# A change to a kernel

A Trainium2 kernel in raw Bass. Each change is traced through the code before it is run; then its result is given, and at the end why.

## The inputs

From the reference program:

~~~python
D_MODEL = 1024
BATCH = 1
SEQ = 256
DEPTH = 2
DEC_BATCH = 1
DEC_SEQ = 64
PAST_LEN = 128
CHUNK = 64
Q_BLOCK = 128
EPS = 1e-6
ROPE_THETA = 10000.0
H_A = 4
DK_A = 48
DV_A = 96
GATE_RANK = 16
GATE_TAU = 16.0
W_B = 256
CONV_W = 3
H_C = 4
D_C = 48
DV_C = 2 * D_C
MIX_WIDTH = H_A * DV_A + W_B + H_C * DV_C
IN_SIZES = (H_A * DK_A, H_A * DK_A, H_A * DV_A, GATE_RANK, H_A * DV_A,
            W_B, W_B, W_B, H_C * 2 * D_C, H_C * 2 * D_C, H_C * DV_C)
N_IN = sum(IN_SIZES)
D_FF = 2816
N_EXPERTS = 8
TOP_K = 2
D_FF_E = 3584
N_DENSE = (DEPTH + 1) // 2
N_MOE = DEPTH // 2
kernel_name = 'hymba_gla_conv_diffattn_streaming_step'
F32 = jnp.float32
_drawn_inputs = setup_inputs
def setup_inputs(seed: int = 0) -> dict:
    key = jax.random.key(seed)
    it = iter(list(jax.random.split(key, 32)))
    def nrm(shape, scale):
        return jax.random.normal(next(it), shape, F32) * scale
    def gain(shape):
        return 1.0 + 0.02 * jax.random.normal(next(it), shape, F32)
    return {
        'x_prompt': nrm((BATCH, SEQ, D_MODEL), 1.0),
        'x_sample': nrm((DEC_BATCH, DEC_SEQ, D_MODEL), 1.0),
        'state_gla': nrm((DEPTH, DEC_BATCH, H_A, DK_A, DV_A), 0.5),
        'state_conv': nrm((DEPTH, DEC_BATCH, CONV_W - 1, W_B), 1.0),
        'cache_k': nrm((DEPTH, DEC_BATCH, PAST_LEN, H_C, 2, D_C), 1.0),
        'cache_v': nrm((DEPTH, DEC_BATCH, PAST_LEN, H_C, DV_C), 1.0),
        'g_mix': gain((DEPTH, D_MODEL)),
        'w_in': nrm((DEPTH, D_MODEL, N_IN), D_MODEL ** -0.5),
        'w_g2': nrm((DEPTH, GATE_RANK, H_A * DK_A), GATE_RANK ** -0.5),
        'b_g2': nrm((DEPTH, H_A * DK_A), 0.1),
        'g_gla': gain((DEPTH, DV_A)),
        'w_conv': nrm((DEPTH, CONV_W, W_B), CONV_W ** -0.5),
        'g_q': gain((DEPTH, D_C)),
        'g_k': gain((DEPTH, D_C)),
        'lambda_q1': nrm((DEPTH, D_C), 0.1),
        'lambda_k1': nrm((DEPTH, D_C), 0.1),
        'lambda_q2': nrm((DEPTH, D_C), 0.1),
        'lambda_k2': nrm((DEPTH, D_C), 0.1),
        'g_sub': gain((DEPTH, DV_C)),
        'w_out': nrm((DEPTH, MIX_WIDTH, D_MODEL), MIX_WIDTH ** -0.5),
        'g_ffn': gain((DEPTH, D_MODEL)),
        'ffn_w_gate': nrm((N_DENSE, D_MODEL, D_FF), D_MODEL ** -0.5),
        'ffn_w_up': nrm((N_DENSE, D_MODEL, D_FF), D_MODEL ** -0.5),
        'ffn_w_down': nrm((N_DENSE, D_FF, D_MODEL), D_FF ** -0.5),
        'w_router': nrm((N_MOE, D_MODEL, N_EXPERTS), D_MODEL ** -0.5),
        'moe_w_gate': nrm((N_MOE, N_EXPERTS, D_MODEL, D_FF_E), D_MODEL ** -0.5),
        'moe_w_up': nrm((N_MOE, N_EXPERTS, D_MODEL, D_FF_E), D_MODEL ** -0.5),
        'moe_w_down': nrm((N_MOE, N_EXPERTS, D_FF_E, D_MODEL), D_FF_E ** -0.5),
    }
def setup_inputs(seed=0):
    import zlib
    import numpy as np
    out = dict(_drawn_inputs(seed))
    spreads = {}
    factors = {'g_gla': 8.863, 'g_sub': 4.133, 'g_ffn': 3.105}
    for name, (base, spread) in spreads.items():
        noise = np.random.default_rng([zlib.crc32(name.encode()), seed]).standard_normal(out[name].shape)
        drawn = base * np.exp(spread * noise) if base else spread * noise
        out[name] = jnp.asarray(drawn.astype(out[name].dtype))
    for name, factor in factors.items():
        out[name] = (out[name] * factor).astype(out[name].dtype)
    return out
~~~

## The kernel

This version passes the check below. Parts that the changes do not touch are left out, as marked.

~~~python
from contextlib import ExitStack
import numpy as np
# ... lines 3 to 8 stand in the diff
ACT = mybir.ActivationFunctionType
AX_X = mybir.AxisListType.X
P = 128
D = 1024
KB = D // P
SEQ, DEC, PAST = 256, 64, 128
T = SEQ + DEC
TILES = [(0, 128), (128, 128), (256, 64)]
NT = len(TILES)
# ... lines 18 to 20 left out
DK = 48
# ... lines 22 to 24 left out
DEPTH = 2
# ... lines 26 to 28 left out
NE = 8
FE = 3584
FC = FE // 512
FEB = FE // P
MAXB = 3
LAM0 = [0.8 - 0.6 * float(np.exp(-0.3 * l)) for l in range(DEPTH)]
# ... lines 35 to 40 left out
for _name, _w in [("ident", 128), ("tri", 128), ("ones", 128), ("scan", T), ("cc", NT * DK), ("ss", NT * DK),
                  ("tok", NT), ("iota8", 8), ("slot", MAXB * P), ("attm", H * CH), ("rowsel", P), ("neg", CH)]:
    CONST[_name] = (_at, _w)
# ... lines 44 to 50 stand in the diff
    UNITS += [("qk", _l), ("bc", _l), ("hb", _l), ("kc", _l), ("qc", _l), ("vc", _l), ("va", _l), ("ra", _l),
              ("wo", _l, 0), ("wo", _l, 1)]
    if _l == 0:
        for _j in range((FB + 3) // 4):
            UNITS += [("g", _j), ("u", _j)]
        UNITS += [("d", _j) for _j in range((FB + 3) // 4)]
# ... lines 57 to 63 stand in the diff
        JOBS_A.append(("xt", i, t))
        JOBS_D.append(("xt", i, t))
JOBS_A += [("par",), ("bcast", 0)]
JOBS_D += [("bcast", 1)]
for _l in range(DEPTH):
# ... lines 69 to 95 left out
class PsumRing:
    def __init__(self, banks, jobs, full, free):
        self.banks, self.full, self.free = banks, full, free
# ... lines 99 to 102 left out
    def begin(self, pe, job):
        n = self.n[job]
        if n >= len(self.banks):
            pe.wait_ge(self.free, n - len(self.banks) + 1)
# ... lines 107 to 110 left out
class Steps:
    def __init__(self, eng, sem):
        self.eng, self.sem, self.n = eng, sem, 0
    def __call__(self, ins):
        ins.then_inc(self.sem, 1)
        self.n += 1
        self.eng.wait_ge(self.sem, self.n)
def build(nc, A, O):
    (y_p, y_s, k_p, v_p, gla_p, conv_p, k_s, v_s, gla_s, conv_s) = O
    hx = nc.dram_tensor("normed_rows", (T, D), F32, kind="Internal").ap()
    ybuf = nc.dram_tensor("expert_rows", (MAXB * NE * P, D), F32, kind="Internal").ap()
    with ExitStack() as ctx:
        def sb(name, shape, dt=F32, stack=ctx):
            return stack.enter_context(nc.sbuf_tensor(name, shape, dt))
        def sem(name):
            return ctx.enter_context(nc.semaphore(name))
        banks = [ctx.enter_context(nc.psum_tensor(f"bank{i}", [P, 512], F32)) for i in range(8)]
        A_full, A_free = sem("A_full"), sem("A_free")
        D_full, D_free = sem("D_full"), sem("D_free")
        S_full, S_free = sem("S_full"), sem("S_free")
        RA_ = PsumRing(banks[0:3], JOBS_A, A_full, A_free)
# ... lines 132 to 140 stand in the diff
        wga = sb("wga", [P, DEPTH, KB, GR])
        wg2 = sb("wg2", [GR, DEPTH, 2, P])
        wr = sb("wr", [P, KB, NE])
        small_ss = sb("small_ss", [P, 18 * DEPTH, 8])
        small_rs = sb("small_rs", [P, 18 * DEPTH, 8])
        half_neg = sb("half_neg", [P, 8])
        zeros = sb("zeros", [P, D])
        CG = sb("CG", [P, DEPTH, 2, NT, DK])
        SG = sb("SG", [P, DEPTH, 2, NT, DK])
        lamt = sb("lamt", [P, 2, DEPTH])
        neglam = sb("neglam", [P, DEPTH])
# ... lines 152 to 154 left out
        ident = C("ident")
        cc = C("cc").rearrange("p (t d) -> p t d", t=NT)
        ssn = C("ss").rearrange("p (t d) -> p t d", t=NT)
        def gcol(norm):
            at = (norm % 2) * 16 + (norm // 2) * 8
            return pcol[:, at:at + 8]
# ... lines 161 to 163 left out
        def bg2(l, pair):
            return pcol[:, 44 + 2 * l + pair:45 + 2 * l + pair]
        bq = bc[:, 0:192].rearrange("p (w l d) -> p w l d", w=2, l=DEPTH)
# ... lines 167 to 182 stand in the diff
        va, vc, sra = ov_(NT, H * DV), ov_(NT, H * DV), ov_(NT, H * DV)
        up, bbs, cbs = ov_(2, T + 4), ov_(2, T), ov_(2, T)
        Yc = sra
        yb = cbs
        gla = mb("gla", [P, 9, 2, T])
# ... lines 188 to 190 left out
        yv = glaf[:, 2 * 2 * T:2 * 2 * T + 2 * (T + 2)].rearrange("p (b n) -> p b n", b=2)
# ... lines 192 to 195 left out
        kdn = mb("kdn", [P, NT, 2, P])
        Ya = mb("Ya", [P, NT, H * DV])
        Yaf = Ya[:].rearrange("p t n -> p (t n)")
        brow, prow = Yaf[0:1, 0:960], Yaf[0:48, 960:960 + P]
        sq = mb("sq", [P, 2, H * DV])
        t1 = mb("t1", [P, 8 * DK])
        t2 = mb("t2", [P, 8 * DK])
        t3 = mb("t3", [P, 8 * DK])
        gaT = t2[0:GR, 0:T]
        pkr = mb("pkr", [P, 8, HW])
        pkT = mb("pkT", [P, H, PAST])
        pv = mb("pv", [P, DEPTH, H * DV])
        att = mb("att", [P, NT, H, CH])
        mx = mb("mx", [P, 2, 2])
        nm = mb("nm", [P, 2, 2])
        sm = mb("sm", [P, 2, 2])
        rc = mb("rc", [P, 2])
        rc2 = mb("rc2", [P, 1])
        S = mb("S", [P, len(CHUNKS) + 1, 2, DV])
        krope = xhat[:, :, 0:512].rearrange("p t (g c) -> p t g c", c=HW)
        qrope = xhat[:, :, 512:1024].rearrange("p t (g c) -> p t g c", c=HW)
        qkp = qrope
        yT = xT
        mix.close()
        ffn = ExitStack()
# ... lines 221 to 226 stand in the diff
        topf = sb("topf", [P, NT, 8])
        oh = sb("oh", [P, NT, 2, NE])
        M = sb("M", [P, NT, NE])
        rank = sb("rank", [P, NT, NE])
        rtmp = sb("rtmp", [P, 2, NE])
        rk2 = sb("rk2", [P, NT, 2])
        ov = sb("ov", [P, 2])
        posf = sb("posf", [P, NT, 2])
        pos = sb("pos", [P, NT, 2], U32)
        gd = sb("gd", [P, NT, 4])
# ... lines 237 to 257 stand in the diff
        xhat_ready = sem("xhat_ready")
        sq_ready = sem("sq_ready")
        ln_ready, d_ready, exps_ready, gk_ready = sem("ln_ready"), sem("d_ready"), sem("exps_ready"), sem("gk_ready")
        rope_ready, att_ready, state_ready, conv_ready = sem("rope_ready"), sem("att_ready"), sem("state_ready"), sem("conv_ready")
        era_ready, ya_ready, yc_ready = sem("era_ready"), sem("ya_ready"), sem("yc_ready")
        nm_ready, am_ready = sem("nm_ready"), sem("am_ready")
        k_out, v_out, st_out, cv_out, y_out = sem("k_out"), sem("v_out"), sem("st_out"), sem("cv_out"), sem("y_out")
# ... lines 265 to 274 stand in the diff
        def ss_count(l, what, t):
            return NS * l + {"kc": 0, "qc": 3, "oa": 6, "oc": 9}[what] + t + 1
        block = ctx.enter_context(nc.Block())
        @block.sync
        def _(sp):
            def cols(w, a, n):
                return w[:, a:a + n].rearrange("(k p) n -> p k n", p=P)
            def source(u):
                kind = u[0]
                if kind in ("g", "u"):
                    w = A["ffn_w_gate" if kind == "g" else "ffn_w_up"]
                    n = min(512, FF - 512 * u[1])
                    return cols(w[0], 512 * u[1], n), (KB, n)
                if kind == "d":
                    n = min(4, FB - 4 * u[1])
                    return A["ffn_w_down"][0, 512 * u[1]:512 * u[1] + P * n, :].rearrange("(b p) n -> p b n", p=P), (n, D)
                if kind == "wo":
                    return A["w_out"][u[1], 512 * u[2]:512 * u[2] + 512, :].rearrange("(b p) n -> p b n", p=P), (4, D)
                a, n = {"qk": (QA, 384), "bc": (BB, 512), "hb": (HB, 256), "kc": (KC, 384), "qc": (QC, 384),
                        "vc": (VC, 384), "va": (VA, 384), "ra": (RA, 384)}[kind]
                return cols(A["w_in"][u[1]], a, n), (KB, n)
            for n, u in enumerate(UNITS):
                src, (b, w) = source(u)
                if n >= RING:
                    sp.wait_ge(unit_used, n - RING + 1)
                sp.dma_start(ring[:, n % RING, 0:b * w].rearrange("p (b n) -> p b n", b=b), src).then_inc(ring_full[n % RING], 16)
            wg_v = A["moe_w_gate"][0].rearrange("e (k p) n -> e p k n", p=P)
# ... lines 302 to 332 stand in the diff
            nc.gpsimd.memset(prow, 0.0).then_inc(prow_zero, 1)
            pool.wait_ge(prow_zero, 1)
            pool.dma_start(prow[0:16, :], A["g_mix"].rearrange("l (k p) -> (l k) p", p=P)).then_inc(prow_in, 16)
# ... lines 336 to 340 left out
            for l in range(DEPTH):
# ... lines 342 to 375 left out
            def keys_and_history_out(l):
                for t in range(NT):
                    pool.wait_ge(rope_ready, 6 * l + t + 1)
                    dst = (k_p[l, 0, P * t:P * t + P] if t < 2 else k_s[l, 0]).rearrange("t h c d -> t (h c) d")
                    pool.dma_start(dst, krope[0:TILES[t][1], t, :, 0:DK]).then_inc(k_out, 16)
                pool.wait_ge(D_free, RD_.emptied(("hb", l, 1)))
                for dst, a in ((conv_p, SEQ), (conv_s, T + 2)):
                    for b in range(2):
                        with nc.allow_non_contiguous_dma(reason="two columns of history"):
                            pool.dma_start(dst[l, 0, :, b * P:b * P + P].rearrange("j p -> p j"), up[:, b, a:a + 2]).then_inc(cv_out, 16)
            def states_out(l):
                pool.wait_ge(D_free, RD_.emptied(("U", l, 4)))
                for dst, c in ((gla_p, 3), (gla_s, 4)):
                    for h in range(2):
                        pool.dma_start(dst[l, 0].rearrange("(r h) d e -> h d r e", h=2)[h], S[HW * h:HW * h + DK, c]).then_inc(st_out, 16)
            for l in range(DEPTH):
# ... lines 392 to 394 left out
                if l:
                    pool.wait_ge(A_free, RA_.emptied(("pk", 0)))
                    pool.wait_ge(st_out, 16 * 4)
                    pool.wait_ge(cv_out, 16 * 4)
# ... lines 399 to 410 left out
            for t, (t0, rows) in enumerate(TILES):
                pool.wait_ge(xhat_ready, 9 + t + 1)
                pool.dma_start(hx[t0:t0 + rows, :], xhat[0:rows, t, :]).then_inc(hx_out, 16)
# ... lines 414 to 417 left out
            def gather():
                pool.indirect_dma_start(out=xg[:], out_offset=None, in_=hx[:, :],
                                        in_offset=bass.IndirectOffsetOnAxis(ap=idc[:, 0:1], axis=0)).then_inc(xg_in, 16)
            nc.gpsimd.tensor_copy(idc[:, 0:1], idx[:, 0:1]).then_inc(idc_ready, 1)
            pool.wait_ge(idc_ready, 1)
            with pool.Fori(0, pairs * 2) as n:
                gather()
                pool.wait_ge(t_full, n * 9 + 2)
                pool.wait_ge(xg_in, n * 16 + 16)
                nc.gpsimd.tensor_copy(idc[:, 0:1], idx[:, bass.ds(n + 1, 1)]).then_inc(idc_ready, 1)
# ... lines 428 to 431 left out
            for t, (t0, rows) in enumerate(TILES):
                for k in range(2):
                    if t:
                        pool.wait_ge(cmb_used, 2 * (t - 1) + k + 1)
                    pool.indirect_dma_start(out=cmb[0:rows, k, :], out_offset=None, in_=ybuf[:, :],
                                            in_offset=bass.IndirectOffsetOnAxis(ap=pos[0:rows, t, k:k + 1], axis=0)).then_inc(cmb_in[k], 16)
        @block.scalar
        def _(act):
# ... lines 440 to 470 left out
            nc.scalar.copy(pcol[:], RA_.bank(("par",))[:, 0:48]).then_inc(A_free, 1)
            act.wait_ge(A_full, RA_.filled(("bcast", 0)))
            nc.scalar.copy(bc[:, 0:480], RA_.bank(("bcast", 0))[:, 0:480]).then_inc(A_free, 1)
# ... lines 474 to 476 left out
            for l in range(DEPTH):
# ... lines 478 to 480 left out
                def copy_a(job, out, in_):
                    act.wait_ge(A_full, RA_.filled(job))
                    nc.scalar.copy(out, in_).then_inc(A_free, 1)
# ... lines 484 to 486 left out
                for t, (t0, rows) in enumerate(TILES):
# ... lines 488 to 490 left out
                    nc.scalar.copy(kr[:, :, t0:t0 + rows], b[:, 2:4, 0:rows]).then_inc(A_free, 1)
# ... lines 492 to 499 left out
                def squares(src, what, t, rows):
# ... lines 501 to 504 left out
                    nc.scalar.activation(sq[0:rows, n % 2, :], src, ACT.Square).then_inc(sq_ready, 1)
# ... lines 506 to 514 left out
                nc.scalar.activation(ed, ed, ACT.Exp, scale=1.0 / 16).then_inc(exps_ready, 1)
# ... lines 516 to 519 left out
                for t, (t0, rows) in enumerate(TILES):
                    if l and t == 0:
                        act.wait_ge(v_out, 16 * 2)
# ... lines 523 to 528 left out
                act.dma_start(v_p[l, 0].rearrange("(t p) h d -> p t (h d)", p=P), vc[:, 0:2]).then_inc(v_out, 16)
                act.dma_start(v_s[l, 0].rearrange("t h d -> t (h d)"), vc[0:DEC, 2]).then_inc(v_out, 16)
                for t, (t0, rows) in enumerate(TILES):
                    act.wait_ge(D_full, RD_.filled(("ra", l, t)))
                    nc.scalar.activation(sra[0:rows, t], RD_.bank(("ra", l, t))[0:rows, 0:384], ACT.Exp, scale=-1.0).then_inc(era_ready, 1)
# ... lines 534 to 536 left out
                for n in range(NT * H + 2):
# ... lines 538 to 548 left out
                    if 1 <= n <= NT * H:
# ... lines 550 to 554 left out
                        if t < 2:
                            nc.scalar.copy(aT[:, m % 2, 0:t + 1, :], b[:, 0:t + 1, :]).then_inc(A_free, 1)
                        else:
                            nc.scalar.copy(aT[:, m % 2, 0, 0:rows], b[:, 0, 0:rows])
                            nc.scalar.copy(aT[0:DEC, m % 2, 1, 0:rows], b[0:DEC, 1, 0:rows]).then_inc(A_free, 1)
# ... lines 560 to 563 left out
                        squares(RD_.bank(("oc", l, t))[0:rows, 0:384], "oc", t, rows)
                for what, b0 in (("ya", 0), ("yc", 5)):
                    for t, (t0, rows) in enumerate(TILES):
                        copy_a((what, l, t), yT[:, b0:b0 + 3, t0:t0 + rows], RA_.bank((what, l, t)).rearrange("p (k n) -> p k n", k=4)[:, 0:3, 0:rows])
                norm_squares(2 * l + 1)
                norm_evacuate(2 * l + 1)
                if l == 0:
                    act.wait_ge(pool_zero, 6)
                    act.dma_start(ybuf[NE * P:, :].rearrange("(n p) d -> p n d", p=P),
                                  zeros[:].unsqueeze(1).to_broadcast([P, (MAXB - 1) * NE, D])).then_inc(ye_out, 16)
                    for f in range(FB):
                        act.wait_ge(A_full, RA_.filled(("g", f)))
                        if f >= 2:
                            act.wait_ge(D_free, RD_.emptied(("u", f - 2)))
                        nc.scalar.activation(sg[:, f % 2], RA_.bank(("g", f))[:, 0:T], ACT.Silu).then_inc(A_free, 1)
            for t, (t0, rows) in enumerate(TILES):
                act.wait_ge(gate_in, t + 1)
                nc.scalar.activation(gd[0:rows, t, 1:2], gd[0:rows, t, 0:1], ACT.Exp).then_inc(gate_out, 1)
            act.nop().then_inc(g_free, 1)
            act.nop().then_inc(y_free, 1)
# ... lines 584 to 619 stand in the diff
                act.wait_ge(cmb_used, 2 * (t + 1))
                act.dma_start(y_p[0, P * t:P * t + P] if t < 2 else y_s[0], x[0:TILES[t][1], t, :]).then_inc(y_out, 16)
            act.wait_ge(y_out, 16 * NT)
            act.wait_ge(k_out, 16 * NT * DEPTH)
            act.wait_ge(v_out, 16 * 2 * DEPTH)
            act.wait_ge(st_out, 16 * 4 * DEPTH)
            act.wait_ge(cv_out, 16 * 4 * DEPTH)
            act.wait_ge(hx_out, 16 * NT)
        @block.vector
        def _(dve):
# ... lines 630 to 636 left out
            lp = t1[:, 0:4 * DK].rearrange("p (v l d) -> p v l d", v=2, l=DEPTH)
# ... lines 638 to 644 left out
            def norm(i):
                for t, (t0, rows) in enumerate(TILES):
                    s = rs_slot(i // 2, "ffn" if i % 2 else "mix", t)
                    dve.wait_ge(rs_ready, s + 1)
                    V.tensor_scalar(xhat[0:rows, t, :], x[0:rows, t, :], small_rs[0:rows, s, 0:1], None, ALU.mult).then_inc(xhat_ready, 1)
                for t, (t0, rows) in enumerate(TILES):
# ... lines 651 to 654 left out
                    V.tensor_tensor(xT[:, 4:8, t0:t0 + rows], RD_.bank(job).rearrange("p (k n) -> p k n", k=4)[:, :, 0:rows],
                                    gcol(i)[:, 4:8].unsqueeze(2).to_broadcast([P, 4, rows]), ALU.mult).then_inc(D_free, 1)
# ... lines 657 to 669 left out
            for l in range(DEPTH):
                norm(2 * l)
                for r in range(2):
                    dve.wait_ge(D_full, RD_.filled(("gl", l, r)))
                    V.tensor_scalar(z[:, r], RD_.bank(("gl", l, r))[:, 0:T], bg2(l, r), None, ALU.add).then_inc(D_free, 1)
                    dve.wait_ge(D_free, RD_.emptied(("gl", l, r)))
                step(V.tensor_scalar(cum, z, 0.0, None, ALU.min))
                for b in range(2):
# ... lines 678 to 684 left out
                    V.tensor_tensor(up[:, b, SEQ + 4:T + 4], hbk[:, SEQ:T], cbs[:, b, SEQ:T], ALU.mult).then_inc(D_free, 1)
# ... lines 686 to 691 left out
                V.tensor_tensor(d1.rearrange("p r (c n) -> p (r c) n", n=CH), c5,
                                c5[:, :, CH // 2 - 1:CH // 2].to_broadcast([P, 10, CH]), ALU.subtract).then_inc(d_ready, 1)
                V.tensor_tensor(ed.rearrange("p r (c n) -> p (r c) n", n=CH),
                                c5[:, :, CH - 1:CH].to_broadcast([P, 10, CH]), c5, ALU.subtract).then_inc(d_ready, 1)
# ... lines 696 to 730 left out
                V.tensor_tensor(yb[:, :, SEQ:T], yv[:, :, SEQ + 2:T + 2], bbs[:, :, SEQ:T], ALU.mult).then_inc(conv_ready, 1)
# ... lines 732 to 742 left out
                for c in range(len(CHUNKS)):
                    dve.wait_ge(D_full, RD_.filled(("U", l, c)))
                    U = RD_.bank(("U", l, c))[:, 0:2 * DV].rearrange("p (r d) -> p r d", r=2)
                    if c == 0:
                        if l:
                            dve.wait_ge(st_out, 16 * 4)
# ... lines 749 to 796 left out
                def add_to_x(job):
                    for t, (t0, rows) in enumerate(TILES):
                        for full, free, R, lo in ((A_full, A_free, RA_, 0), (D_full, D_free, RD_, 512)):
                            dve.wait_ge(full, R.filled(job(t)))
                            xs = x[0:rows, t, lo:lo + 512]
                            V.tensor_tensor(xs, xs, R.bank(job(t))[0:rows, :], ALU.add).then_inc(free, 1)
                add_to_x(lambda t: ("wo", l, t))
                norm(2 * l + 1)
                if l == 0:
                    for f in range(FB):
                        dve.wait_ge(D_full, RD_.filled(("u", f)))
                        dve.wait_ge(A_free, RA_.emptied(("g", f)))
                        V.tensor_tensor(hT[:, f, :], sg[:, f % 2], RD_.bank(("u", f))[:, 0:T], ALU.mult).then_inc(D_free, 1)
                    add_to_x(lambda t: ("dn", t))
            i8 = C("iota8")
            for t, (t0, rows) in enumerate(TILES):
                dve.wait_ge(D_full, RD_.filled(("lg", t)))
                V.tensor_copy(lgs[0:rows, t], RD_.bank(("lg", t))[0:rows, 0:NE]).then_inc(D_free, 1)
# ... lines 815 to 817 left out
                V.tensor_tensor(gd[0:rows, t, 0:1], top[0:rows, t, 1:2], top[0:rows, t, 0:1], ALU.subtract).then_inc(gate_in, 1)
# ... lines 819 to 823 left out
            for t, (t0, rows) in enumerate(TILES):
                dve.wait_ge(D_full, RD_.filled(("rk", t)))
                V.tensor_copy(rank[0:rows, t], RD_.bank(("rk", t))[0:rows, 0:NE]).then_inc(D_free, 1)
# ... lines 827 to 830 left out
            V.tensor_reduce(cntm[0:1, 0:1], RD_.bank(("cnt",))[0:1, 0:NE], AX_X, ALU.max).then_inc(D_free, 1)
# ... lines 832 to 836 left out
            V.tensor_scalar(npair[0:1, 0:1], cntm[0:1, 3:4], float(NE // 2), None, ALU.add).then_inc(pairs_ready, 1)
            step(V.memset(idx[:], 0))
            for e in range(NE):
                if e >= 2:
                    dve.wait_ge(G_used, e - 1)
                for t, (t0, rows) in enumerate(TILES):
                    last = V.tensor_scalar(G[0:rows, e % 2, t], C("slot", rows), rankm[0:rows, t, e:e + 1], None, ALU.is_equal)
                last.then_inc(G_ready, 1)
            dve.wait_ge(D_full, RD_.filled(("idx",)))
            V.tensor_copy(idx[:, 0:MAXB * NE], RD_.bank(("idx",))[:, 0:MAXB * NE]).then_inc(idx_ready, 1)
            for t, (t0, rows) in enumerate(TILES):
# ... lines 848 to 852 left out
                for b in range(1, MAXB):
                    step(V.tensor_scalar(ov[0:rows], rk2[0:rows, t], float(P * b), float(NE * P - P), ALU.is_ge, ALU.mult))
                    step(V.tensor_tensor(posf[0:rows, t], posf[0:rows, t], ov[0:rows], ALU.add))
                V.tensor_copy(pos[0:rows, t], posf[0:rows, t]).then_inc(pos_ready, 1)
                dve.wait_ge(gate_out, t + 1)
                step(V.tensor_scalar(gd[0:rows, t, 0:1], gd[0:rows, t, 1:2], 1.0, None, ALU.add))
# ... lines 859 to 876 stand in the diff
                    xs = x[0:rows, t, :]
                    V.scalar_tensor_tensor(out=xs, in0=cmb[0:rows, k, :], scalar=gd[0:rows, t, 2 + k:3 + k], in1=xs,
# ... lines 879 to 881 left out
        def _(pe):
            TE = nc.tensor
            owed = [0]
            step = Steps(pe, pe_step)
            def issue(ins):
                if owed[0]:
                    ins.then_inc(unit_used, 1)
                    owed[0] -= 1
                return ins
            def mm(out, lhsT, rhs, start, stop):
                return issue(TE.matmul(out, lhsT, rhs, start=start, stop=stop))
            def tr(out, in_, rows):
                return issue(TE.transpose(out, in_, ident[0:rows, 0:rows]))
            def unit(u):
                n = UNIT[u]
                pe.wait_ge(ring_full[n % RING], 16 * (n // RING + 1))
                return ring[:, n % RING, :]
            def done():
                assert owed[0] == 0
                owed[0] = 1
            pe.wait_ge(const_in, 16)
            pe.wait_ge(prow_in, 64)
            tr(RA_.begin(pe, ("par",))[:, 0:48], prow, 48).then_inc(A_full, 1)
            pe.wait_ge(brow_in, 16 * 8)
            for i, (R, full) in enumerate(((RA_, A_full), (RD_, D_full))):
                mm(R.begin(pe, ("bcast", i))[:, 0:480], C("ones", 1), brow[0:1, 480 * i:480 * i + 480], True, True).then_inc(full, 1)
            def norm(i):
                for t, (t0, rows) in enumerate(TILES):
                    pe.wait_ge(xhat_ready, 3 * i + t + 1)
                    for R, full, k0 in ((RA_, A_full, 0), (RD_, D_full, 4)):
# ... lines 912 to 914 left out
                        last.then_inc(full, 1)
# ... lines 916 to 918 left out
            for l in range(DEPTH):
# ... lines 920 to 923 left out
                def features(R, full, job, lhs, rows):
# ... lines 925 to 927 left out
                    last.then_inc(full, 1)
                def tokens(R, full, what):
                    w = unit((what, l))
                    for t, (t0, rows) in enumerate(TILES):
# ... lines 932 to 934 left out
                        last.then_inc(full, 1)
# ... lines 936 to 952 left out
                for r in range(2):
                    pe.wait_ge(A_free, RA_.emptied(("ga", l)))
                    TE.matmul(RD_.begin(pe, ("gl", l, r))[:, 0:T], wg2[:, l, r, :], gaT, start=True, stop=True).then_inc(D_full, 1)
# ... lines 956 to 1069 left out
                def down(job, blocks, lhs, unit_of):
# ... lines 1071 to 1074 left out
                    for b in range(blocks):
                        if b % 4 == 0:
                            w = unit(unit_of(b // 4))
                        for t, (t0, rows) in enumerate(TILES):
                            for i, full in enumerate((A_full, D_full)):
                                o = 1024 * (b % 4) + 512 * i
                                last = mm(bs[t, i][0:rows, :], lhs(b, t0, rows), w[:, o:o + 512], b == 0, b == blocks - 1)
                                if b == blocks - 1:
                                    last.then_inc(full, 1)
# ... lines 1084 to 1107 left out
            for t, (t0, rows) in enumerate(TILES):
                pe.wait_ge(M_ready, t + 1)
                b = RD_.begin(pe, ("rk", t))[0:rows, 0:NE]
                for s in range(t):
                    mm(b, C("ones")[:, 0:rows], M[:, s, :], s == 0, False)
                mm(b, C("tri", rows)[:, 0:rows], M[0:rows, t, :], t == 0, True).then_inc(D_full, 1)
            b = RD_.begin(pe, ("cnt",))[:, 0:NE]
            for t, (t0, rows) in enumerate(TILES):
                last = mm(b, C("ones", rows), M[0:rows, t, :], t == 0, t == NT - 1)
            last.then_inc(D_full, 1)
            b = RD_.begin(pe, ("idx",))
            for e in range(NE):
                pe.wait_ge(G_ready, e + 1)
                for s in range(MAXB):
                    for t, (t0, rows) in enumerate(TILES):
                        last = mm(b[:, NE * s + e:NE * s + e + 1], G[0:rows, e % 2, t, P * s:P * s + P], C("tok", rows)[:, t:t + 1], t == 0, t == NT - 1)
                if e < NE - 1:
                    last.then_inc(G_used, 1)
            last.then_inc(D_full, 1)
            assert owed[0] == 0
            pe.wait_ge(A_free, RA_.count)
            pe.wait_ge(D_free, RD_.count - 1)
            pe.wait_ge(idx_ready, 1)
# ... lines 1131 to 1136 stand in the diff
                        pe.wait_ge(t_free, base + (first + i - 1))
                    for k in range(4):
                        last = tr(tb[(first + i) % 2][:, 128 * k:128 * k + 128], xg[:, 512 * i + 128 * k:512 * i + 128 * k + 128], P)
                    last.then_inc(t_full, 1)
# ... lines 1141 to 1188 stand in the diff
_OUTS = [(1, SEQ, D), (1, DEC, D), (DEPTH, 1, SEQ, H, 2, DK), (DEPTH, 1, SEQ, H, DV), (DEPTH, 1, H, DK, DV), (DEPTH, 1, 2, 256),
         (DEPTH, 1, DEC, H, 2, DK), (DEPTH, 1, DEC, H, DV), (DEPTH, 1, H, DK, DV), (DEPTH, 1, 2, 256)]
def _constants():
# ... lines 1192 to 1196 left out
    at("ident")[:] = np.eye(P)
    at("tri")[:] = p[:, None] < p[None, :]
    at("ones")[:] = 1
    at("scan")[:] = np.arange(T) % CH != 0
    half = DK // 2
    freq = np.float32(10000.0) ** (-np.arange(half, dtype=np.float32) / np.float32(half))
# ... lines 1203 to 1226 left out
~~~

## The check

Each version is built for the chip and then run in the instruction-level simulator with its race detector on. The run must end, and the outputs must be finite and agree with the reference within bounds. A version can fail by a data race, a semaphore race, a deadlock, NaN or inf, wrong values, a read of memory that it has not written, or a refusal by the build. The simulator fills memory that was never written with NaN and refuses most reads of bytes that still belong to an earlier tile. The race detector takes semaphore waits and drains, with what follows from them, as order. Queue order serves between TensorE's matmuls and transposes, except in the row-tile case below; on another engine it does not order a compute instruction's write after an earlier compute instruction's read, whatever the distance. It also counts as data races, when nothing orders them, two engines on one PSUM bank and 32-partition quadrant, reads included; two matmuls from different row tiles of one tiling mode into one bank and quadrant; and two Pool instructions in which different Q7 cores both read or both write the same 16 partitions, the cores being counted from each operand's start partition. A wait on an engine's compute instruction covers its earlier compute instructions. Most reads of SBUF or PSUM bytes last written under another tensor's name are refused, padding included.

## Change 1, to the kernel above

~~~diff
--- before.py
+++ after.py
@@ -3,6 +3,7 @@
 import concourse.bass as bass
 from concourse import mybir
 F32 = mybir.dt.float32
+FR = mybir.dt.float32r
 I32 = mybir.dt.int32
 U32 = mybir.dt.uint32
 ALU = mybir.AluOpType
@@ -44,7 +45,6 @@
     _at += _w
 CONST_W = _at
 RING = 4
-MRING = 6
 SLOT = KB * 512
 UNITS = []
 for _l in range(DEPTH):
@@ -57,7 +57,13 @@
 UNIT = {u: n for n, u in enumerate(UNITS)}
 U0 = len(UNITS)
 UE = 3 * FC
-MSLOT = [(U0 + _i) % RING for _i in range(RING)] + list(range(RING, MRING))
+PIECE = SLOT // 2
+NP = 2 * UE
+PR = 7
+SR = 3
+assert 2 * NP % PR == 0 and 2 * NP % SR == 0 and PR * PIECE <= RING * SLOT
+HT_AT = [4 * _j + 11 for _j in range(FC - 1)] + [4 * FC + 7]
+X_AT = NP - 3
 JOBS_A, JOBS_D, JOBS_S = [], [], []
 def _norm_jobs(i):
     for t in range(NT):
@@ -132,9 +138,7 @@
         RD_ = PsumRing(banks[3:6], JOBS_D, D_full, D_free)
         RS_ = PsumRing(banks[6:8], JOBS_S, S_full, S_free)
         x = sb("x", [P, NT, D])
-        xhat = sb("xhat", [P, NT, D])
-        xT = sb("xT", [P, KB, T])
-        ring = sb("ring", [P, MRING, SLOT])
+        ring = sb("ring", [P, RING, SLOT])
         const = sb("const_sb", [P, CONST_W])
         pcol = sb("pcol", [P, 48])
         bc = sb("bc", [P, 960])
@@ -167,16 +171,19 @@
         bl = bc[:, 192:576].rearrange("p (v l d) -> p v l d", v=4, l=DEPTH)
         bgla = bc[:, 576:768].rearrange("p (l d) -> p l d", l=DEPTH)
         bsub = bc[:, 768:960].rearrange("p (l d) -> p l d", l=DEPTH)
+        front = ExitStack()
+        xhat = sb("xhat", [P, NT, D], F32, front)
+        xT = sb("xT", [P, KB, T], F32, front)
         mix = ExitStack()
         def mb(name, shape, dt=F32):
             return sb(name, shape, dt, mix)
-        over = ring[:, RING:MRING, :].rearrange("p s n -> p (s n)")
+        over = mb("over", [P, 8192])
         taken = [0]
         def ov_(*shape):
             n = int(np.prod(shape))
             a = over[:, taken[0]:taken[0] + n]
             taken[0] += n
-            assert taken[0] <= (MRING - RING) * SLOT
+            assert taken[0] <= 8192
             names = " ".join("abc"[:len(shape)])
             return a.rearrange(f"p ({names}) -> p {names}", **dict(zip("abc", shape)))
         qT, kT = ov_(H, T), ov_(H, T)
@@ -221,6 +228,12 @@
         hT = sb("hT", [P, FB, T], F32, ffn)
         sg = sb("sg", [P, 2, T], F32, ffn)
         ffn.close()
+        front.close()
+        hmT_hi = sb("hmT_hi", [P, FEB, P], FR)
+        ye = sb("ye", [P, D])
+        hm = sb("hm", [P, 2, 512])
+        split_hi = sb("split_hi", [P, SR, PIECE], FR)
+        split_lo = sb("split_lo", [P, SR, PIECE], FR)
         lgs = sb("lgs", [P, NT, NE])
         top = sb("top", [P, NT, 8])
         topi = sb("topi", [P, NT, 8], U32)
@@ -237,21 +250,25 @@
         cntm = sb("cntm", [P, 4])
         npair = sb("npair", [1, 2], I32)
         rankm = sb("rankm", [P, NT, NE])
-        G = sb("G", [P, 2, NT, MAXB * P])
         idx = sb("idx", [P, MAXB * NE + 1], U32)
         idc = sb("idc", [P, 1], U32)
         xg = sb("xg", [P, D])
-        xgT = sb("xgT", [P, KB, P])
+        xgT_hi = sb("xgT_hi", [P, KB, P], FR)
+        xgT_lo = sb("xgT_lo", [P, KB, P], FR)
         hs = sb("hs", [P, 2, 512])
-        hm = sb("hm", [P, 2, 512])
-        hmT = sb("hmT", [P, FEB, P])
-        ye = sb("ye", [P, D])
+        routing = ExitStack()
+        G = sb("G", [P, 2, NT, MAXB * P], F32, routing)
+        routing.close()
+        loop_only = ExitStack()
+        hmT_lo = sb("hmT_lo", [P, FEB, P], FR, loop_only)
+        loop_only.close()
         cmb = sb("cmb", [P, 2, D])
         const_in, prow_in, brow_in, x_in, w_small = sem("const_in"), sem("prow_in"), sem("brow_in"), sem("x_in"), sem("w_small")
         prow_zero, wg2_zero, pool_zero = sem("prow_zero"), sem("wg2_zero"), sem("pool_zero")
         past_in, hist_in, s0_in = sem("past_in"), sem("hist_in"), sem("s0_in")
         ring_full = [sem(f"ring_full{i}") for i in range(RING)]
-        mring_full = [sem(f"mring_full{i}") for i in range(MRING)]
+        piece_full = [sem(f"piece_full{i}") for i in range(PR)]
+        hi_ready, lo_ready, piece_used, th_ready = sem("hi_ready"), sem("lo_ready"), sem("piece_used"), sem("th_ready")
         unit_used = sem("unit_used")
         bcast_ready, tables_ready, lam_exp = sem("bcast_ready"), sem("tables_ready"), sem("lam_exp")
         rows_sq, ss_ready, rs_ready = sem("rows_sq"), sem("ss_ready"), sem("rs_ready")
@@ -265,10 +282,11 @@
         hx_out, gate_in, gate_out, M_ready = sem("hx_out"), sem("gate_in"), sem("gate_out"), sem("M_ready")
         G_ready, G_used, idx_ready, pairs_ready, pos_ready = sem("G_ready"), sem("G_used"), sem("idx_ready"), sem("pairs_ready"), sem("pos_ready")
         idc_ready, xg_in, ye_out, rows_out = sem("idc_ready"), sem("xg_in"), sem("ye_out"), sem("rows_out")
-        g_full, g_free, u_full, u_free = sem("g_full"), sem("g_free"), sem("u_full"), sem("u_free")
+        g_free, u_free = sem("g_free"), sem("u_free")
         t_full, t_free, y_free = sem("t_full"), sem("t_free"), sem("y_free")
         cmb_in, cmb_used = [sem(f"cmb_in{k}") for k in range(2)], sem("cmb_used")
         pe_step, dve_step, act_step, pool_step = sem("pe_step"), sem("dve_step"), sem("act_step"), sem("pool_step")
+        raw = ring[:].rearrange("p s n -> p (s n)")
         NS = 12
         def rs_slot(l, what, t):
             return 18 * l + {"mix": 0, "kc": 3, "qc": 6, "oa": 9, "oc": 12, "ffn": 15}[what] + t
@@ -302,31 +320,28 @@
             wu_v = A["moe_w_up"][0].rearrange("e (k p) n -> e p k n", p=P)
             wd_v = A["moe_w_down"][0].rearrange("e (c b p) n -> e c p b n", b=4, p=P)
             def pair(e, first):
-                for i in range(2 * UE):
-                    h, j = divmod(i, UE)
-                    s = MSLOT[i % MRING]
-                    if i < RING:
-                        sp.wait_ge(unit_used, first + (i - RING + 1))
-                    else:
-                        sp.wait_ge(unit_used, first + max(0, i - MRING + 1))
-                    if i == RING:
-                        sp.wait_ge(v_out, 16 * 2 * DEPTH)
-                        sp.wait_ge(cv_out, 16 * 4 * DEPTH)
+                for i in range(2 * NP):
+                    h, q = divmod(i, NP)
+                    j, half = q // 2, q % 2
+                    s = i % PR
+                    sp.wait_ge(lo_ready, first + (i + 1))
                     if j < 2 * FC:
                         w = wg_v if j % 2 == 0 else wu_v
-                        src = w[bass.ds(e + h, 1), :, :, 512 * (j // 2):512 * (j // 2) + 512]
-                        dst = ring[:, s, :].rearrange("p (k n) -> p k n", k=KB)
+                        src = w[bass.ds(e + h, 1), :, 4 * half:4 * half + 4, 512 * (j // 2):512 * (j // 2) + 512]
                     else:
-                        src = wd_v[bass.ds(e + h, 1), j - 2 * FC]
-                        dst = ring[:, s, :].rearrange("p (b n) -> p b n", b=4)
-                    sp.dma_start(dst, src.rearrange("e p k n -> p (e k) n")).then_inc(mring_full[s], 16)
+                        src = wd_v[bass.ds(e + h, 1), j - 2 * FC, :, 2 * half:2 * half + 2, :]
+                    src = src.rearrange("e p k n -> p (e k) n")
+                    dst = raw[:, s * PIECE:(s + 1) * PIECE].rearrange("p (k n) -> p k n", k=src.shape[1])
+                    sp.dma_start(dst, src).then_inc(piece_full[s], 16)
+            sp.wait_ge(unit_used, U0 - 1)
+            sp.wait_ge(lo_ready, PR)
             with sp.Fori(0, NE // 2) as ip:
-                pair(ip * 2, ip * (2 * UE) + U0)
+                pair(ip * 2, ip * (2 * NP))
             sp.wait_ge(pairs_ready, 1)
             more = sp.value_load(npair[0:1, 1:2], min_val=0, max_val=NE // 2 * (MAXB - 1))
             with sp.If(more > 0):
                 with sp.Fori(0, more) as ip:
-                    pair((ip % (NE // 2)) * 2, ip * (2 * UE) + (U0 + NE * UE))
+                    pair((ip % (NE // 2)) * 2, ip * (2 * NP) + NE * NP)
         @block.gpsimd
         def _(pool):
             step = Steps(pool, pool_step)
@@ -584,36 +599,41 @@
             act.wait_ge(pairs_ready, 1)
             pairs = act.value_load(npair[0:1, 0:1], min_val=NE // 2, max_val=NE // 2 * MAXB)
             tb = [banks[4], banks[5]]
-            def xg_halves(base, first):
+            def xg_hi(base, first):
                 for k in range(KB):
                     if k % 4 == 0:
                         act.wait_ge(t_full, base + k // 4 + 1)
                     b = tb[(first + k // 4) % 2]
-                    last = nc.scalar.activation(xgT[:, k, :], b[:, 128 * (k % 4):128 * (k % 4) + 128], ACT.Copy, scale=gcol(3)[:, k:k + 1])
+                    last = nc.scalar.activation(xgT_hi[:, k, :], b[:, 128 * (k % 4):128 * (k % 4) + 128], ACT.Copy, scale=gcol(3)[:, k:k + 1])
                     if k % 4 == 3:
-                        last.then_inc(t_free, 1)
-            xg_halves(0, 0)
+                        last.then_inc(th_ready, 1)
+            xg_hi(0, 0)
             with act.Fori(0, pairs) as ip:
-                for h in range(2):
-                    def t_copy(j):
+                for i in range(2 * NP):
+                    h, q = divmod(i, NP)
+                    act.wait_ge(piece_full[i % PR], ip * (16 * 2 * NP // PR) + 16 * (i // PR + 1))
+                    act.wait_ge(piece_used, ip * (2 * NP) + (i + 1))
+                    nc.scalar.copy(split_hi[:, i % SR, :], raw[:, (i % PR) * PIECE:(i % PR + 1) * PIECE]).then_inc(hi_ready, 1)
+                    if q % 4 == 0 and 1 <= q // 4 <= FC:
+                        j = q // 4 - 1
+                        m = FC * h + j
+                        act.wait_ge(piece_used, ip * (2 * NP) + (NP * h + 4 * j + 2 + SR))
+                        act.wait_ge(u_free, ip * (2 * FC) + max(m, 1))
+                        nc.scalar.activation(hs[:, m % 2, :], banks[m % 2][:], ACT.Silu).then_inc(g_free, 1)
+                    if q in HT_AT:
+                        j = HT_AT.index(q)
                         n = 2 + 9 * h + j
                         act.wait_ge(t_full, ip * 18 + (n + 1))
-                        nc.scalar.copy(hmT[:, 4 * j:4 * j + 4, :].rearrange("p b n -> p (b n)"), tb[n % 2][:]).then_inc(t_free, 1)
-                    for j in range(FC):
-                        m = FC * h + j
-                        act.wait_ge(g_full, ip * (2 * FC) + (m + 1))
-                        act.wait_ge(u_free, ip * (2 * FC) + max(m, 1))
-                        nc.scalar.activation(hs[:, m % 2, :], banks[m % 2][:], ACT.Silu).then_inc(g_free, 1)
-                        if j:
-                            t_copy(j - 1)
-                    t_copy(FC - 1)
-                    xg_halves(ip * 18 + (9 * h + 9), 9 * h + 9)
-                    act.wait_ge(unit_used, ip * (2 * UE) + (U0 + UE * (h + 1)))
-                    act.wait_ge(ye_out, ip * 32 + 16 * (h + 1))
-                    nc.scalar.copy(ye[:, 0:512], banks[6][:])
-                    nc.scalar.copy(ye[:, 512:1024], banks[7][:]).then_inc(y_free, 1)
-                    act.wait_ge(y_free, ip * 2 + (h + 2))
-                    act.dma_start(ybuf[bass.ds(ip * (2 * P) + h * P, P), :], ye[:]).then_inc(ye_out, 16)
+                        nc.scalar.copy(hmT_hi[:, 4 * j:4 * j + 4, :].rearrange("p b n -> p (b n)"), tb[n % 2][:]).then_inc(th_ready, 1)
+                    if q == X_AT:
+                        xg_hi(ip * 18 + (9 * h + 9), 9 * h + 9)
+                    if q == NP - 1:
+                        act.wait_ge(piece_used, ip * (2 * NP) + (NP * (h + 1) + SR))
+                        act.wait_ge(ye_out, ip * 32 + 16 * (h + 1))
+                        nc.scalar.copy(ye[:, 0:512], banks[6][:])
+                        nc.scalar.copy(ye[:, 512:1024], banks[7][:]).then_inc(y_free, 1)
+                        act.wait_ge(y_free, ip * 2 + (h + 2))
+                        act.dma_start(ybuf[bass.ds(ip * (2 * P) + h * P, P), :], ye[:]).then_inc(ye_out, 16)
             act.wait_ge(ye_out, pairs * 32 + 16)
             nc.scalar.copy(hs[0:1, 0, 0:1], ye[0:1, 0:1]).then_inc(rows_out, 1)
             for t in range(NT):
@@ -859,18 +879,41 @@
                 step(V.reciprocal(gd[0:rows, t, 2:3], gd[0:rows, t, 0:1]))
                 step(V.tensor_tensor(gd[0:rows, t, 3:4], gd[0:rows, t, 1:2], gd[0:rows, t, 2:3], ALU.mult))
             dve.nop().then_inc(u_free, 1)
+            dve.nop().then_inc(lo_ready, PR)
             dve.wait_ge(pairs_ready, 1)
             pairs = dve.value_load(npair[0:1, 0:1], min_val=NE // 2, max_val=NE // 2 * MAXB)
+            tb = [banks[4], banks[5]]
+            def xg_lo(first, base):
+                for k in range(KB):
+                    if k % 4 == 0:
+                        dve.wait_ge(th_ready, base + (first + k // 4 + 1))
+                    b = tb[(first + k // 4) % 2]
+                    last = V.scalar_tensor_tensor(out=xgT_lo[:, k, :], in0=b[:, 128 * (k % 4):128 * (k % 4) + 128], scalar=gcol(3)[:, k:k + 1],
+                                                  in1=xgT_hi[:, k, :].bitcast(F32), op0=ALU.mult, op1=ALU.subtract)
+                    if k % 4 == 3:
+                        last.then_inc(t_free, 1)
+            xg_lo(0, 0)
             with dve.Fori(0, pairs) as ip:
-                for m in range(2 * FC):
-                    h, j = divmod(m, FC)
-                    dve.wait_ge(u_full, ip * (2 * FC) + (m + 1))
-                    dve.wait_ge(g_free, ip * (2 * FC) + (m + 2))
-                    if j >= 2:
-                        dve.wait_ge(t_full, ip * 18 + (2 + 9 * h + j - 1))
-                    else:
-                        dve.wait_ge(t_full, ip * 18 + (2 + 9 * h))
-                    V.tensor_tensor(hm[:, m % 2, :], hs[:, m % 2, :], banks[2 + m % 2][:], ALU.mult).then_inc(u_free, 1)
+                for i in range(2 * NP):
+                    h, q = divmod(i, NP)
+                    dve.wait_ge(hi_ready, ip * (2 * NP) + (i + 1))
+                    V.tensor_tensor(split_lo[:, i % SR, :], raw[:, (i % PR) * PIECE:(i % PR + 1) * PIECE],
+                                    split_hi[:, i % SR, :].bitcast(F32), ALU.subtract).then_inc(lo_ready, 1)
+                    if q % 4 == 2 and 1 <= q // 4 <= FC:
+                        j = q // 4 - 1
+                        m = FC * h + j
+                        dve.wait_ge(piece_used, ip * (2 * NP) + (NP * h + 4 * j + 4 + SR))
+                        dve.wait_ge(g_free, ip * (2 * FC) + (m + 2))
+                        dve.wait_ge(t_full, ip * 18 + (2 + 9 * h + max(j - 1, 0)))
+                        V.tensor_tensor(hm[:, m % 2, :], hs[:, m % 2, :], banks[2 + m % 2][:], ALU.mult).then_inc(u_free, 1)
+                    if q in HT_AT:
+                        j = HT_AT.index(q)
+                        n = 2 + 9 * h + j
+                        dve.wait_ge(th_ready, ip * 18 + (n + 1))
+                        V.tensor_tensor(hmT_lo[:, 4 * j:4 * j + 4, :].rearrange("p b n -> p (b n)"), tb[n % 2][:],
+                                        hmT_hi[:, 4 * j:4 * j + 4, :].rearrange("p b n -> p (b n)").bitcast(F32), ALU.subtract).then_inc(t_free, 1)
+                    if q == X_AT:
+                        xg_lo(9 * h + 9, ip * 18)
             for t, (t0, rows) in enumerate(TILES):
                 for k in range(2):
                     dve.wait_ge(cmb_in[k], 16 * (t + 1))
@@ -1131,6 +1174,7 @@
             pe.wait_ge(pairs_ready, 1)
             pairs = pe.value_load(npair[0:1, 0:1], min_val=NE // 2, max_val=NE // 2 * MAXB)
             tb = [banks[4], banks[5]]
+            pe.nop().then_inc(piece_used, SR)
             def xg_T(first, base):
                 for i in range(2):
                     if base is not None:
@@ -1141,48 +1185,49 @@
             pe.wait_ge(xg_in, 16)
             xg_T(0, None)
             with pe.Fori(0, pairs) as ip:
-                for h in range(2):
-                    def slot(i):
-                        n = UE * h + i
-                        s = MSLOT[n % MRING]
-                        pe.wait_ge(mring_full[s], ip * (16 * 2 * UE // MRING) + 16 * (n // MRING + 1))
-                        return ring[:, s, :]
-                    def h_T(j):
-                        m, n = FC * h + j, 2 + 9 * h + j
+                for i in range(2 * NP):
+                    h, q = divmod(i, NP)
+                    hi, lo = split_hi[:, i % SR, :], split_lo[:, i % SR, :]
+                    j, half = q // 2, q % 2
+                    if q == 0:
+                        pe.wait_ge(t_free, ip * 18 + (2 + 9 * h))
+                    if j < 2 * FC and half == 0:
+                        m = FC * h + j // 2
+                        pe.wait_ge(u_free if j % 2 else g_free, ip * (2 * FC) + max(m, 1))
+                    if q == 4 * FC:
+                        pe.wait_ge(y_free, ip * 2 + (h + 1))
+                    if q >= 4 * FC and half == 0:
+                        pe.wait_ge(t_free, ip * 18 + (2 + 9 * h + j - 2 * FC + 1))
+                    pe.wait_ge(lo_ready, ip * (2 * NP) + (i + 1 + PR))
+                    if j < 2 * FC:
+                        o = banks[2 * (j % 2) + (FC * h + j // 2) % 2][:]
+                        for k in range(4):
+                            kk = 4 * half + k
+                            c = slice(512 * k, 512 * k + 512)
+                            TE.matmul(o, xgT_hi[:, kk, :], hi[:, c], start=kk == 0, stop=False)
+                            TE.matmul(o, xgT_hi[:, kk, :], lo[:, c], start=False, stop=False)
+                            last = TE.matmul(o, xgT_lo[:, kk, :], hi[:, c], start=False, stop=kk == KB - 1)
+                    else:
+                        for k in range(2):
+                            b = 4 * (j - 2 * FC) + 2 * half + k
+                            cs = [slice(1024 * k + 512 * n, 1024 * k + 512 * n + 512) for n in range(2)]
+                            for n in range(2):
+                                TE.matmul(banks[6 + n][:], hmT_hi[:, b, :], hi[:, cs[n]], start=b == 0, stop=False)
+                                TE.matmul(banks[6 + n][:], hmT_hi[:, b, :], lo[:, cs[n]], start=False, stop=False)
+                            for n in range(2):
+                                last = TE.matmul(banks[6 + n][:], hmT_lo[:, b, :], hi[:, cs[n]], start=False, stop=b == FEB - 1)
+                    last.then_inc(piece_used, 1)
+                    if q in [a - 4 for a in HT_AT]:
+                        c = HT_AT.index(q + 4)
+                        m, n = FC * h + c, 2 + 9 * h + c
                         pe.wait_ge(u_free, ip * (2 * FC) + (m + 2))
                         pe.wait_ge(t_free, ip * 18 + (n - 1))
                         for k in range(4):
-                            last = tr(tb[n % 2][:, 128 * k:128 * k + 128], hm[:, m % 2, 128 * k:128 * k + 128], P)
+                            last = TE.transpose(tb[n % 2][:, 128 * k:128 * k + 128], hm[:, m % 2, 128 * k:128 * k + 128], ident)
                         last.then_inc(t_full, 1)
-                    pe.wait_ge(t_free, ip * 18 + (2 + 9 * h))
-                    for j in range(FC):
-                        m = FC * h + j
-                        for i, (full, free) in enumerate(((g_full, g_free), (u_full, u_free))):
-                            w = slot(2 * j + i)
-                            pe.wait_ge(free, ip * (2 * FC) + max(m, 1))
-                            for k in range(KB):
-                                last = mm(banks[2 * i + m % 2][:], xgT[:, k, :], w[:, 512 * k:512 * k + 512], k == 0, k == KB - 1)
-                            last.then_inc(full, 1)
-                            done()
-                        if j:
-                            h_T(j - 1)
-                    pe.wait_ge(y_free, ip * 2 + (h + 1))
-                    for j in range(FC):
-                        if j == 1:
-                            h_T(FC - 1)
-                        if j == 3:
-                            pe.wait_ge(xg_in, ip * 32 + 16 * (h + 2))
-                            xg_T(9 * h + 9, ip * 18)
-                        w = slot(2 * FC + j)
-                        pe.wait_ge(t_free, ip * 18 + (2 + 9 * h + j + 1))
-                        for k in range(4):
-                            for i in range(2):
-                                last = mm(banks[6 + i][:], hmT[:, 4 * j + k, :], w[:, 1024 * k + 512 * i:1024 * k + 512 * i + 512],
-                                          j == 0 and k == 0, j == FC - 1 and k == 3)
-                        if j < FC - 1:
-                            done()
-                        else:
-                            last.then_inc(unit_used, 1)
+                    if q == X_AT - 4:
+                        pe.wait_ge(xg_in, ip * 32 + 16 * (h + 2))
+                        xg_T(9 * h + 9, ip * 18)
 _INS = ['x_prompt', 'x_sample', 'state_gla', 'state_conv', 'cache_k', 'cache_v', 'g_mix', 'w_in', 'w_g2', 'b_g2', 'g_gla',
         'w_conv', 'g_q', 'g_k', 'lambda_q1', 'lambda_k1', 'lambda_q2', 'lambda_k2', 'g_sub', 'w_out', 'g_ffn',
         'ffn_w_gate', 'ffn_w_up', 'ffn_w_down', 'w_router', 'moe_w_gate', 'moe_w_up', 'moe_w_down']
~~~

### Trace

1. The diff in order:
- Adds the float32r name `FR`.
- Drops `MRING`/`MSLOT`; adds `PIECE`, `NP`, `PR`, `SR`, `HT_AT`, `X_AT`.
- Shrinks `ring` from 6 slots to 4.
- Puts `xhat` and `xT` into a stack `front`, and makes `over` a mix tensor of 8192 floats.
- After `front.close()`, places `hmT_hi`, `ye`, `hm`, `split_hi` and `split_lo`.
- Overlays `G`, `hmT_lo` and `cmb`.
- Adds semaphores `piece_full`, `hi_ready`, `lo_ready`, `piece_used`, `th_ready`; drops `g_full`, `u_full`, `mring_full`.
- SP loads half-slots, and its waits on `v_out` and `cv_out` go.
- ACT makes the high parts, DVE the low parts, and PE runs three matmuls per product.

2. Constants. FC = 7, UE = 21, NP = 42 and 2·NP = 84. 84/7 = 12 and 84/3 = 28, both whole. PIECE = 2048 floats, and seven pieces are 14336 floats ≤ 16384. `HT_AT` = 11, 15, 19, 23, 27, 31, 35; `X_AT` = 39.

3. Do the SP and split counts close? DVE gives `lo_ready` PR = 7 up front. SP waits `first + i + 1`, so piece 0 needs 1 and piece 7 needs 8, which is the low part of piece 0. That low part needs `hi_ready` 1, so both readers of the piece are done. PE waits `i + 1 + 7`, the low part of piece i. ACT waits `piece_used` ≥ i+1 with 3 given up front: at i = 3 it needs 4, PE's piece 0, the former user of split slot 0. Next trip, `piece_full[0]` must reach 16·12 + 16 = 208, the thirteenth load. Counts agree.

4. Does the loop deadlock? PE piece 0 needs `t_free` ≥ 2 from `xg_lo(0, 0)`, which needs `th_ready` 1 and 2 from `xg_hi(0, 0)`. At q = 4 ACT does its copy, then Silu of j = 0 with `piece_used` ≥ 2+3 = 5, PE's pieces 0 and 1, the gate product. DVE at q = 6 waits 4+3 = 7, PE's piece 3, the up product. `g_free` ≥ 2 is one nop plus that Silu. PE transposes at q = 7 after `u_free` ≥ 2. ACT copies `hmT_hi` at q = 11, and DVE its low part. At q = 28 PE needs `t_free` ≥ 3, given at q = 11. At q = 34, with j−14 = 3, it needs 6, given at 23; at q = 40 it needs 9, given at 35. The last transpose (q = 31) needs Silu and product 6 at q = 28 and 30. The next `xg` transposes at q = 35 need `t_free` from q = 31 and 35, and neither waits on PE beyond piece 35−3. It closes.

5. Are the new operands legal? Both matmul operands are float32r, written by ACT or DVE under that dtype. `scalar_tensor_tensor` takes one tensor from PSUM and one from SBUF, which fits the Trainium skill's "PSUM" page on at most one PSUM tensor input for VectorE. Banks 4 and 5 pass PE `t_full` → ACT `th_ready` → DVE `t_free` → PE, one engine at a time. Banks 0–3, 6 and 7 pass by `piece_used` and the free counts. No fault there.

6. The new overlay in bytes, from the base F of `front`. `xhat` takes 12288 and `xT` 10240, so `over` begins at F + 22528. After the close, `hmT_hi` takes 14336, `ye` 4096 and `hm` 4096, again 22528. So `split_hi` begins exactly at `over[0]` and its 24576 bytes cover floats 0 to 6143. `split_lo` covers the rest and beyond.

7. Contents of `over`: `qT`, `kT` 0–2559; `va` 2560–3711; `vc` 3712–4863; `sra` 4864–6015; `up` 6016–6663; `bbs` 6664–7303; `cbs` 7304–7943. The total of 7944 fits 8192. `vc` is read by the two `v_out` DMAs on the ACT queue, `up` by the four `cv_out` DMAs on the Pool queue.

8. What orders the layer-1 `vc` reads before ACT writes `split_hi`? The writer is `nc.scalar.copy(split_hi[:, i % SR, :], ...)`. Slot 1 covers floats 2048–4095 and slot 2 covers 4096–6143, so i = 1 and i = 2 land on `vc`. The waits in front are `piece_full`, `piece_used`, `pairs_ready` and `t_full`. The old SP code had `sp.wait_ge(v_out, 16 * 2 * DEPTH)` and `sp.wait_ge(cv_out, 16 * 4 * DEPTH)` before the slots over this memory. Both are removed, and SP's new waits are `unit_used`, `lo_ready` and `pairs_ready`. ACT's next printed wait on the full count, `act.wait_ge(v_out, 16 * 2 * DEPTH)`, stands at the very end. The Trainium skill's "DMA: Bandwidth & Descriptors" page says only the full semaphore count means a transfer has landed, so having issued the DMA on the ACT queue gives no order. PE and DVE consuming the projections says nothing of the output DMA either.

9. Does `up` fare better? `split_hi` slot 2 ends at 6143, over `up` 6016–6143, and DVE writes `split_lo` slot 0 over the rest. `cv_out` at 128 is waited only at ACT's end. Pool waits `cv_out` 64 under `if l`, which covers layer 0 alone.

10. Is there an earlier case? `ffn` opens after `mix.close()` with `front` still open, so `hT` (22·320 = 7040 floats) also begins at `over[0]`. Before the change `over` lay in `ring` and `hT` did not touch it. In layer 0 DVE writes `hT[:, f, :]` after waits on `D_full` and `A_free`. Block f = 11 covers floats 3520–3839, reaching `vc`; f = 18 covers 5760–6079, reaching `up`. The printed layer-0 path has no wait on `v_out` or `cv_out`: ACT's is `if l and t == 0`, Pool's is `if l`, and both come after this FFN. No hunk adds one. Lines 749–796 are left out, so an unseen wait cannot be excluded; the printed lines give none.

11. Other overlays. `G` under `hmT_lo`: PE's last reads of `G` precede its `t_full` transposes, and DVE writes `hmT_lo` after them. `cmb` over `hmT_lo`: the wait before the first gather is in left-out lines 428–431. `hmT_hi` over `xhat`: the `hx_out` reads must end before the gather, and line 414 on is left out. Nothing is charged to these.

12. Weighing. Counts, banks and operands hold. The moved `over` now lies under `hT` and `split_hi`/`split_lo`, while the layer-0 DMA reads of `vc` and `up` and the layer-1 read of `vc` have no completion wait ahead of the new writers. These reads are unordered against the new writes whatever the timing, and the layer-0 pair is met first. The forecast is a data race between the `v_out` DMA's read of `vc` and DVE's write of `hT`, with the `split_hi` case behind it.

Verdict before the run: it fails with a data race (chance of passing: 12 in 100).

### Result

The version failed with a data race.

~~~text
RaceCondition: Single-core race (core 0)
WRITE(hT) without proper synchronization with prior op READ(over) that updates v_out to 16, but this WRITE only waited on v_out >= 0. The prior op is SDMA packets on HWDGE queue of Activation (qActDynamicHW) engines 0,1,2,3,4,5,6,7,8,9,10,11,12,13,14,15 (#11 on engine 0).
Prior Instruction I-1685 : ACT DMACopy wait:S[A_free]>=23 out=[dt.float32@out_3_set:[[384, 128], [49152, 2], [1, 384]]] in=[dt.float32@over_set+3712:[[8192, 128], [384, 2], [1, 384]]] queue=qActDynamicHW mode=Copy oob_is_err=True cce_op=AluOpType.bypass single_packet=False ant_dge_precooked=True  update:S[v_out]+=16
Current Instruction I-3312 : DVE TensorTensor wait:S[A_free]>=68 out=[dt.float32@hT_set+3520:[[7040, 128], [1, 320]]] in=[dt.float32@sg_set+320:[[640, 128], [1, 320]], dt.float32@bank3_set:[[512, 128], [1, 320]]] op=AluOpType.mult  update:S[D_free]++1
~~~

## Trying a fix

Step 10 found this: nothing orders I-3312's write of `hT` from 3520 after I-1685's read of `vc` at `over` float 3712, the write having waited `v_out` >= 0. Completion waits are needed before `hT` and, per steps 8 and 9, the splits; layer 1's likely history load into `up` must await the last `hT` read.

~~~diff
--- before.py
+++ after.py
@@ -412,4 +412,5 @@
                     pool.wait_ge(st_out, 16 * 4)
                     pool.wait_ge(cv_out, 16 * 4)
+                    pool.wait_ge(D_free, RD_.emptied(("dn", NT - 1)))
                     loads(l)
                 for what, n, width in (("kc", DK, 8), ("qc", DK, 8), ("oa", DV, 4), ("oc", DV, 4)):
@@ -608,4 +609,7 @@
                     if k % 4 == 3:
                         last.then_inc(th_ready, 1)
+            act.wait_ge(v_out, 16 * 2 * DEPTH)
+            act.wait_ge(cv_out, 16 * 4 * DEPTH)
+            act.wait_ge(st_out, 16 * 4 * DEPTH)
             xg_hi(0, 0)
             with act.Fori(0, pairs) as ip:
@@ -824,4 +828,6 @@
                 norm(2 * l + 1)
                 if l == 0:
+                    dve.wait_ge(v_out, 16 * 2)
+                    dve.wait_ge(cv_out, 16 * 4)
                     for f in range(FB):
                         dve.wait_ge(D_full, RD_.filled(("u", f)))
~~~

DVE now holds full counts of both output DMAs before `hT`, and ACT holds both layers' counts before the splits; DVE inherits them through `hi_ready`. The `st_out` wait guards `hmT_lo` should it reach `S`. Pool holds its layer-1 loads until the last `dn` bank is emptied, and layer 0 seems to need nothing from it by then. Left-out lines may hide a one-time memset in `over` or another reuse, so some risk remains. Chance of passing: 77 in 100.

The patched version read memory that it had not written, or went out of bounds.

~~~text
RuntimeError: Attempt to read data for sbuf tensor over (id: 24) accessed memory that's potentially conflicting with
  - hT (line 130, 
~~~

### A second try, on top of the first

The first fault is gone, but the first patch fell short: it ordered accesses, while `hT` still destroys what `over` holds. The message, cut after "(line 130, ", shows a read of `over` bytes last written under `hT`. `hT` covers floats 0 to 7039, all of `up` at 6016 to 6663. Likely the reader is layer 1's convolution: the printed outputs use `up` columns 256 on, so the prompt's leading two are history, likely zeroed once in a left-out line; layer 1 writes nothing there. Originally `over` lay in `ring`, beyond `hT`; `over = mb("over", [P, 8192])` as the first mix tensor set this off. This repair keeps `hT` and `sg` off all 8192 floats, whatever padding is read. Reserving them in `ffn` puts `hT` back at `gla`, and makes the layer-0 waits needless; ACT's remain.

~~~diff
--- before.py
+++ after.py
@@ -226,4 +226,5 @@
         mix.close()
         ffn = ExitStack()
+        sb("over_kept", [P, 8192], F32, ffn)
         hT = sb("hT", [P, FB, T], F32, ffn)
         sg = sb("sg", [P, 2, T], F32, ffn)
@@ -412,5 +413,4 @@
                     pool.wait_ge(st_out, 16 * 4)
                     pool.wait_ge(cv_out, 16 * 4)
-                    pool.wait_ge(D_free, RD_.emptied(("dn", NT - 1)))
                     loads(l)
                 for what, n, width in (("kc", DK, 8), ("qc", DK, 8), ("oa", DV, 4), ("oc", DV, 4)):
@@ -828,6 +828,4 @@
                 norm(2 * l + 1)
                 if l == 0:
-                    dve.wait_ge(v_out, 16 * 2)
-                    dve.wait_ge(cv_out, 16 * 4)
                     for f in range(FB):
                         dve.wait_ge(D_full, RD_.filled(("u", f)))
~~~

`hT` and `sg` need 7680 floats behind the 8192 reserved, 15872 in all; `over`, `gla`, `kdn` and `Ya` alone take 15872, so they stay within the mix span and lie over the same mix tensors as before the change. `over` then stays whole through layer 0. The MoE tensors are written only after layer 1, with ACT's waits in front. The remaining risk is a fault of the expert loop or `hmT_lo` that no run has reached. Chance of passing: 84 in 100.

The patched version passed the check.

The run confirms the first message's fault and the loss of `over` contents gone; the patched version was not run on a chip. It cures both: `hT` and `sg` leave `over` whole. No part of the change goes, only reuse of 8192 floats during the layer-0 FFN. ACT's waits were not tested alone, and `st_out` may be needless. The second try says too much in placing ACT's waits in front of all MoE tensors. They stand in front of ACT's and DVE's writes for the expert products, but not in front of DVE's routing writes such as `lgs` and `G`, nor of Pool's first gather into `xg`. What those lie over depends partly on left-out lines, and for them there is only the simulator's pass. Both tries guessed at left-out lines: a history load, and columns zeroed once, which the pass does not prove.

## Why change 1 failed

The deciding rule is in the Trainium skill's "DMA: Bandwidth & Descriptors" page: only the full semaphore count shows that a transfer has finished, its read of `vc` included. In the passing kernel place protected layer 0: `over` lay in `ring` slots 4 and 5, away from `hT`. SP's waits on `v_out` and `cv_out` then protected it from the expert weights.

The second fault follows another rule. A wait orders accesses to shared bytes but does not bring back what the new tenant overwrote. The check refuses most reads of bytes last written under another tensor's name. Some bytes of `over` therefore had to survive layer 0's FFN, or be written again before layer 1 read them. The message does not name them; the leading columns of `up` are the likely ones. Separate bytes for `hT` answer both rules in layer 0. The `split_hi` and `split_lo` writes come after the last layer, so there only the order of the output DMAs matters.

A chip could be harmed both ways. A late DMA read would send FFN values to `v_p`. Layer 1 would compute with FFN values if the refused bytes enter a result; a read of padding alone would do no harm, and the cut message does not tell which it was. How late that DMA runs on a chip was not measured.

The trace in hindsight. Step 10 decided it: it named `hT` over `over`, block f = 11 and the missing wait. It left lines 749–796 open; the message's `v_out >= 0` settles that doubt for this write. Step 10 looked at order alone, and no step asked whether layer 1 still needs contents of `over` that `hT` replaces, the fault that the second run showed. The case of steps 8 and 9, `split_hi` and `split_lo` over layer-1 `vc` and `up`, was not reported by any run; the patched version has ACT's waits against it. Step 11 rested on left-out lines, and the pass closes its overlays only for the simulator. Step 3 did not test `unit_used` at `U0 - 1`; SP's following wait for `lo_ready` at `PR`, which DVE gives after PE's routing jobs, supplies that order.

To carry over. When a buffer moves into a stack whose bytes are reused, list every DMA that still reads it and look, for each new tenant's writing engine, for a wait on that DMA's full count, its own or one that it inherits by waiting for another engine. Include tenants that the diff does not touch, such as `hT`. Then ask whether any bytes of the buffer are expected to survive the tenant; if so, no wait suffices, and they need a place of their own or a fresh write.
